# A change to a kernel

A Trainium2 kernel in Tile. Each change is traced through the code before it is run; then its result is given, and at the end why.

## The inputs

From the reference program:

~~~python
D_MODEL = 2048
BATCH = 1
SEQ = 256
DEPTH = 1
CHUNK = 64
N_MIXERS = 2
EPS = 1e-6
GLA_HEADS = 4
GLA_KEY_WIDTH = D_MODEL // 2
GLA_VAL_WIDTH = D_MODEL
GLA_DK = GLA_KEY_WIDTH // GLA_HEADS
GLA_DV = GLA_VAL_WIDTH // GLA_HEADS
GLA_GATE_RANK = 16
GLA_GATE_TEMP = 16.0
GLA_IN_WIDTH = 2 * GLA_KEY_WIDTH + 2 * GLA_VAL_WIDTH + GLA_GATE_RANK
S5_WIDTH = D_MODEL // 2
S5_GROUP = 16
S5_GROUPS = S5_WIDTH // S5_GROUP
S5_STATE = 64
S5_DT_MIN = 1e-3
S5_DT_MAX = 1e-1
S5_EIG_CLIP = -1e-4
MLP_HIDDEN = 4 * D_MODEL
N_HEADS = 8
HEAD_DIM = 128
ATTN_W = N_HEADS * HEAD_DIM
MOBA_BLOCK = 256
MOBA_TOPK = 3
MOBA_QCHUNK = 64
N_BUCKETS = 32
MAX_DISTANCE = 128
LRU_W = D_MODEL // 2
LRU_BLOCKS = 8
LRU_BW = LRU_W // LRU_BLOCKS
LRU_CONV = 4
LRU_C = 8.0
SC_W = D_MODEL // 2
SC_CONV = 3
D_FF = 4 * D_MODEL
N_BRANCH = 3
IN_SPLITS = (ATTN_W, ATTN_W, ATTN_W, LRU_W, LRU_W, SC_W, SC_W, SC_W, N_BRANCH * D_MODEL)
N_IN = sum(IN_SPLITS)
_drawn_inputs = setup_inputs
def setup_inputs(seed=0):
    out = dict(first_inputs(seed))
    for name, value in second_inputs(seed + 1).items():
        if name != "x":
            out[name + "_2"] = value
    return out
def setup_inputs(seed=0):
    import zlib
    import numpy as np
    out = dict(_drawn_inputs(seed))
    spreads = {}
    factors = {'gla_o_norm': 5.062,
     'mlp_norm': 2.989,
     'norm_mix_g_2': 2.793,
     'gate_b_2': 8.0,
     'rel_table_2': 6.578,
     'lru_ba_2': 64.0,
     'lru_bx_2': 28.693,
     'norm_mlp_g_2': 11.793,
     'final_g_2': 7.798,
     'lru_conv_b_2': 7.747}
    for name, (base, spread) in spreads.items():
        noise = np.random.default_rng([zlib.crc32(name.encode()), seed]).standard_normal(out[name].shape)
        drawn = base * np.exp(spread * noise) if base else spread * noise
        out[name] = __import__('jax').numpy.asarray(drawn.astype(out[name].dtype))
    for name, factor in factors.items():
        out[name] = (out[name] * factor).astype(out[name].dtype)
    return out
~~~

## The kernel

This version passes the check below. Parts that the changes do not touch are left out, as marked.

~~~python
import math
from contextlib import ExitStack
import numpy as np
import concourse.bass as bass
from concourse import mybir
from concourse.masks import make_identity
F32 = mybir.dt.float32
F32R = mybir.dt.float32r
AF = mybir.ActivationFunctionType
ALU = mybir.AluOpType
AX = mybir.AxisListType
D = 2048
S = 256
KB = 512
EPS = 1e-6
LOOK = 3
RAW = 3
BUDGET = 1
WARM = 8
NSLOT = 26
class Job:
    def __init__(self, w, kts, act, ev, key, need=None, pre=None, swap=False):
        self.w, self.kts, self.act, self.ev, self.key, self.swap = w, kts, act, ev, key, swap
        self.need = need or (lambda kt: ())
        self.pre = pre
def two_blocks(tc, A, out):
    nc = tc.nc
    es = ExitStack()
    with es:
        cp = es.enter_context(tc.tile_pool(name="cp", bufs=1))
        rawp = es.enter_context(tc.tile_pool(name="rawp", bufs=RAW))
        whp = es.enter_context(tc.tile_pool(name="whp", bufs=LOOK + 1))
        slp = es.enter_context(tc.tile_pool(name="slp", bufs=NSLOT))
        t2p = es.enter_context(tc.tile_pool(name="t2p", bufs=5))
        t1p = es.enter_context(tc.tile_pool(name="t1p", bufs=6))
        smp = es.enter_context(tc.tile_pool(name="smp", bufs=24))
        ps = es.enter_context(tc.tile_pool(name="ps", bufs=2, space=bass.MemoryType.PSUM))
        dr = es.enter_context(tc.tile_pool(name="dr", bufs=1, space=bass.MemoryType.DRAM))
        es.enter_context(tc.manual_schedule())
        V, ACT, PE, POOL = nc.vector, nc.scalar, nc.tensor, nc.gpsimd
        def slot(shape, dt=F32, name="s"):
            return slp.tile(shape, dt, name=name, tag="s")
        def t2(name="t2", shape=(128, 512)):
            return t2p.tile(list(shape), F32, name=name, tag="t2")
        def t1(name="t1"):
            return t1p.tile([128, 256], F32, name=name, tag="t1")
        def sm(n, name="sm"):
            return smp.tile([128, n], F32, name=name, tag="sm")
        def tpt(shape, name="tp"):
            return ps.tile(shape, F32, name=name, tag="tp", bufs=2)
        def flat(ap):
            return ap.rearrange("p a b -> p (a b)")
        active, gens = [], {}
        turn = {"now": None, "held": None}
        def start(key, gen):
            rec = [gen, None, False, key]
            gens[key] = rec
            active.append(rec)
            return rec
        def advance(rec):
            outer, turn["now"] = turn["now"], rec
            try:
                rec[1] = next(rec[0]) or 0
            except StopIteration:
                rec[2] = True
                active.remove(rec)
            turn["now"] = outer
        def done(key):
            return key in gens and gens[key][2]
        def tick():
            ready = []
            for rec in list(active):
                w = rec[1]
                if rec[2]:
                    continue
                if w is None:
                    advance(rec)
                elif isinstance(w, tuple):
                    if done(w):
                        ready.append(rec)
                elif w > 0:
                    rec[1] -= 1
                else:
                    ready.append(rec)
            for rec in ready[:BUDGET if len(active) < 5 else BUDGET + 1]:
                if not rec[2]:
                    advance(rec)
        def drain(key):
            rec = gens[key]
            while not rec[2]:
                if isinstance(rec[1], tuple):
                    drain(rec[1])
                advance(rec)
        xres = cp.tile([128, 2, D], F32, name="xres")
        cst = cp.tile([128, 128], F32, name="cst")
        ident = cst
        cols = cp.tile([128, 164], F32, name="cols")
        colA, colB = cols[:, 0:48], cols[:, 48:164]
        ones = cp.tile([128, 128], F32, name="ones")
        chm = cp.tile([128, 256], F32, name="chm")
        Dch = cp.tile([128, 8, 4], F32, name="Dch")
        hb2 = cp.tile([128, 16], F32, name="hb2")
        sp2 = cp.tile([128, 8], F32, name="sp2")
        offB = {n: sum(k for _, k in VEC_B[:i]) for i, (n, _) in enumerate(VEC_B)}
        def bc(n, kt):
            o = offB[n] + kt
            return colB[:, o:o + 1]
# ... lines 108 to 111 left out
        def plan():
            for j in jobs:
                first = len(halves)
                for g in range(0, len(j.kts), 4):
                    ks = j.kts[g:g + 4]
                    ci = len(chunks)
                    chunks.append((j, ks))
                    for h in range(0, 4, 2):
                        halves.append([j, ci, h, ks[h:h + 2], False, False])
                halves[first][4] = True
                halves[-1][5] = True
        def dma_chunk(pieces=1, between=None):
            ci = st["dma"]
# ... lines 125 to 128 left out
            raw = rawp.tile([128, 4, KB], F32, name="raw")
# ... lines 130 to 137 left out
        def split_half(hooks=(None, None)):
# ... lines 139 to 142 left out
            j, ci, h = halves[s][:3]
            while st["dma"] <= ci:
                dma_chunk()
            src = raws[ci][:, h:h + 2, :]
            wh = whp.tile([128, 2, KB], F32R, name="wh")
            wl = whp.tile([128, 2, KB], F32R, name="wl")
            whs[s] = (wh, wl)
            if ci == 0:
                for i in range(2):
# ... lines 152 to 154 left out
                    V.tensor_tensor(wl[:, i], src[:, i], wh[:, i].bitcast(F32), op=ALU.subtract)
            else:
                ACT.activation(flat(wh), flat(src), AF.Copy)
                V.tensor_tensor(flat(wl), flat(src), flat(wh.bitcast(F32)), op=ALU.subtract)
            if h == 2:
                del raws[ci]
                while st["dma"] < min(ci + RAW + 1, len(chunks)) and not st["hold"]:
                    dma_chunk()
        def mm(o, l, r, a, b):
            PE.matmul(o, l, r, start=a, stop=b)
        def swapped(s, acc, x, wh, wl, first, last):
            def long(n, i):
                mm(acc[n], wh[:, i, n * 128:(n + 1) * 128], flat(x[i]), first and i == 0, last and i == 1)
            def short(n, i):
                mm(acc[n][:, 0:256], wl[:, i, n * 128:(n + 1) * 128], x[i][:, 0, :], False, False)
# ... lines 170 to 172 left out
            elif first:
                order = [(f, n + m, i) for n in (0, 2) for f in (long, short) for m in range(2) for i in range(2)]
            else:
                order = [(f, n, i) for f in ((long, short) if s % 2 == 0 else (short, long)) for n, i in both]
            for f, n, i in order:
                f(n, i)
        def products(s, j, acc, x, wh, wl, first, last, toks=(0, 1)):
            if j.swap:
                swapped(s, acc, x, wh, wl, first, last)
            else:
                for i in range(2):
                    a, b = first and i == 0, last and i == 1
                    for t in toks:
                        xh = x[i][:, 0, t * 128:(t + 1) * 128]
                        xl = x[i][:, 1, t * 128:(t + 1) * 128]
                        mm(acc[t], xh, wh[:, i], a, False)
                        mm(acc[t], xh, wl[:, i], False, False)
                        mm(acc[t], xl, wh[:, i], False, b)
        def run():
            acc = None
            for s in range(len(halves)):
                j, ci, h, ks, is_first, is_last = halves[s]
                for k in ks:
                    for key in j.need(k):
                        drain(key)
                if is_first:
                    if j.pre:
                        j.pre()
                    acc = [ps.tile([128, KB], F32, name="acc", tag="acc", bufs=6) for _ in range(4 if j.swap else 2)]
                look = min(LOOK, 1 + s // 3)
                while st["split"] <= min(s + look, len(halves) - 1):
                    split_half()
                if s == len(halves) - 4:
                    for t in range(2):
                        j.ev.early(t)
                        for q in range(s, s + 4):
                            x = [j.act(k) for k in halves[q][3]]
                            if not halves[q][5]:
                                products(q, j, acc, x, *whs[q], False, q == s + 2, (t,))
                                continue
                            j.ev.most(acc, t)
                            wh, wl = whs[q]
                            for h in range(2):
                                c = slice(h * 256, (h + 1) * 256)
                                o = ps.tile([128, KB], F32, name="acc", tag="acc", bufs=6)[:, c]
                                products(q, j, [o, o], x, wh[:, :, c], wl[:, :, c], True, True, (t,))
                                j.ev.part(o, t, h)
                        j.ev.scale(t)
# ... lines 221 to 223 left out
                if is_last:
                    start(j.key, j.ev(acc))
                tick()
            while active:
                tick()
        def pair_transpose(src, pr, name="tp"):
            tp = tpt([128, 2, 256], name)
            for i in range(2):
                for t in range(2):
                    PE.transpose(tp[:, i, t * 128:(t + 1) * 128], src(t, 2 * pr + i), ident)
            return tp
        def act_tile(name):
            return slot([128, 2, 2, 256], F32R, name)
        def split_pair(dst, src, mul=None):
            h, l = dst[:, :, 0, :], dst[:, :, 1, :]
            if mul is None:
                ACT.activation(h, src, AF.Copy)
                V.tensor_tensor(l, src, h.bitcast(F32), op=ALU.subtract)
            else:
                ACT.activation(h, src, AF.Copy, scale=mul)
                V.scalar_tensor_tensor(l, src, mul, h.bitcast(F32), op0=ALU.mult, op1=ALU.subtract)
        def split_cols(dst, src, cols):
            for i in range(2):
                split_one(dst, src, i, cols[i])
        def split_one(dst, src, i, col):
            h, l = dst[:, i, 0, :], dst[:, i, 1, :]
            ACT.activation(h, src[:, i, :], AF.Copy, scale=col)
            V.scalar_tensor_tensor(l, src[:, i, :], col, h.bitcast(F32), op0=ALU.mult, op1=ALU.subtract)
        def split_any(d, src, pr, cols, mul):
            if cols is None:
                split_pair(d, src, mul)
            else:
                split_cols(d, src, cols[2 * pr:2 * pr + 2])
        def g_moves(full, turned):
            while turn["held"] is not None and turn["held"] is not turn["now"]:
                yield turn["held"][3]
            turn["held"] = turn["now"]
            blk = t2p.tile([128, 2, 4, 4, 32], F32, name="blk", tag="blk", bufs=1)
            for t in range(2):
                V.transpose(blk[:, t].rearrange("p f q c -> p (f q c)"), full(t))
            to = turned.rearrange("p f (t q c) -> p f t q c", t=2, q=4)
            fr = blk.rearrange("p t f q c -> p f t q c")
            for a in range(4):
                yield 0
                for z in range(4):
                    o, i = to[32 * z:32 * z + 32, :, :, a, :], fr[32 * a:32 * a + 32, :, :, z, :]
                    if z % 2:
                        ACT.activation(o, i, AF.Copy)
                    else:
                        V.tensor_copy(o, i)
            turn["held"] = None
        def g_turn(full, name, b, cols, mul, rest=1):
            turned = slot([128, 4, 256], F32, "turned")
            yield from g_moves(full, turned)
            for pr in range(2):
                if rest or not pr:
                    yield 0
                d = T[name, 2 * b + pr] = act_tile("a")
                split_any(d, turned[:, 2 * pr:2 * pr + 2, :], pr, cols, mul)
        def g_split(full, name, b, cols=None, mul=None):
            if b < (2 if name == "o1" else 3):
                yield from g_turn(full, name, b, cols, mul)
                return
            def src(t, i):
                return full(t)[:, i * 128:(i + 1) * 128]
# ... lines 289 to 291 left out
            for pr in range(2):
                d = T[name, 2 * b + pr] = act_tile("a")
                split_any(d, tps[pr], pr, cols, mul)
                if pr == 0:
                    yield 0
        def g_sum(acc, dst):
            for n in range(4):
                r = t1("right")
                ACT.activation(r, acc[n][:, 256:512], AF.Copy)
                V.tensor_tensor(dst[:, n, :], acc[n][:, 0:256], r, op=ALU.add)
        def g_rows_cols(acc, dst, cols=None):
            rows = []
            for t in range(2):
                y = t2("rows")
                if cols is None:
                    ACT.activation(y, acc[t], AF.Copy)
                elif t == 0:
                    ACT.activation(y, acc[t], AF.Copy, scale=cols[:, t:t + 1])
                else:
                    V.tensor_scalar(y, acc[t], cols[:, t:t + 1], None, op0=ALU.mult)
                rows.append(y)
            yield 0
            yield from g_moves(lambda t: rows[t], dst)
        def over4(ap):
            return ap[:, None, :].to_broadcast([128, 4, 256])
        def g_bcast(dst, cols):
            dgs = []
            for t in range(2):
                dg = t1("diag")[:, 0:128]
                V.tensor_scalar(dg, ident, cols[:, t:t + 1], None, op0=ALU.mult)
                dgs.append(dg)
            yield 1
            tp = tpt([128, 256], "rb")
            for t in range(2):
                mm(tp[:, t * 128:(t + 1) * 128], ones, dgs[t], True, True)
            yield 0
            V.tensor_copy(dst, tp)
# ... lines 329 to 341 left out
        def xblk(t, b):
            return xres[:, t, b * KB:(b + 1) * KB]
        def xsub(t, b, i):
            return xres[:, t, b * KB + i * 128:b * KB + (i + 1) * 128]
        def sumsq(ss, t, b):
            junk = t2("junk")
            ACT.activation(junk, xblk(t, b), AF.Square, accum_out=ss[:, t, b:b + 1])
        def total(dst, ss):
            V.tensor_reduce(dst, ss, axis=AX.X, op=ALU.add)
        T = {}
        def keep(name, n):
            T[name] = cp.tile([128, n], F32, name=name)
            return T[name]
        def stats(name):
            T[name] = cp.tile([128, 2, 4], F32, name=name)
            return T[name]
# ... lines 358 to 360 left out
        def load_x(b):
            nc.sync.dma_start(xres[:, :, b * KB:(b + 1) * KB], xd[:, :, b * KB:(b + 1) * KB])
        def load_xt(b, k0=0, k1=4, q=nc.sync):
            if b < 2 and k0 == 0:
                T["xt", b] = slot([128, 4, 256], F32, "xt")
            elif b >= 2:
                T["xt", b] = T["xt", b - 2]
            q.dma_start(T["xt", b][:, k0:k1, :], xtd[:, 4 * b + k0:4 * b + k1, :])
        def prep_xt(b):
            for pr in range(2):
                d = T["x1", 2 * b + pr] = act_tile("a")
                for i in range(2):
                    split_one(d, T["xt", b][:, 2 * pr:2 * pr + 2, :], i, colA[:, 4 * b + 2 * pr + i:4 * b + 2 * pr + i + 1])
                    yield 0
        def prep_x(name, b, cols):
            yield from g_split(lambda t: xblk(t, b), name, b, cols=cols)
        def acts(name):
            return lambda k: T[name, k // 2][:, k % 2]
        def x_need(name):
            return lambda k: ((name, k // 4),) if k >= 4 else ()
        rs1 = keep("rs1", 2)
        rs1h = keep("rs1h", 2)
        R1 = keep("R1", 256)
        R1q = keep("R1q", 256)
        def g_rs1():
# ... lines 386 to 398 left out
            V.tensor_scalar(rs1h, rs1, 0.5, None, op0=ALU.mult)
            yield from g_bcast(R1, rs1)
            V.tensor_scalar(R1q, R1, 1.0 / 16.0, None, op0=ALU.mult)
        def ev_q(hf):
            def f(acc):
                q = T["qT", hf] = slot([128, 4, 256], F32, "qT")
                if hf:
                    yield from g_rows_cols(acc, q)
                else:
                    g_sum(acc, q)
                yield ("rs1",)
                V.tensor_tensor(q, q, over4(R1q), op=ALU.mult)
            return f
        def pre_glow():
            wgl = T["wgl"] = t1p.tile([128, 16, 16], F32, name="wgl", tag="t1")
            wgu = T["wgu"] = slot([96, 1024], F32, "wgu")
            nc.sync.dma_start(wgl, w_in[:, 6144:6160].rearrange("(k p) n -> p k n", p=128))
            for i in range(6):
                nc.sync.dma_start(wgu[16 * i:16 * i + 16, :], A["gla_w_gate_up"][0])
            start(("glow",), g_glow())
        def g_glow():
# ... lines 420 to 446 left out
            E = T["E"] = [slot([128, 4, 256], F32, "E") for _ in range(2)]
            U = [slot([128, 4, 256], F32, "U") for _ in range(2)]
# ... lines 449 to 485 left out
            for hf in range(2):
                V.tensor_tensor(E[hf], E[hf], over4(R1), op=ALU.mult)
                yield 0
        def ev_k(hf):
            def f(acc):
                k = T["kT", hf] = slot([128, 4, 256], F32, "kT")
                yield from g_rows_cols(acc, k)
                yield ("glow",)
                V.tensor_tensor(k, k, T["E"][hf], op=ALU.mult)
            return f
        def ev_v(h):
            def f(acc):
                T["v", h] = slot([128, 2, KB], F32, "v")
                ACT.activation(T["v", h][:, 0, :], acc[0], AF.Copy, scale=rs1[:, 0:1])
                V.tensor_scalar(T["v", h][:, 1, :], acc[1], rs1[:, 1:2], None, op0=ALU.mult)
                start(("head", h), g_head(h))
                yield 0
            return f
        def g_head(h):
# ... lines 505 to 509 left out
            P = t2("P", (128, 384))
# ... lines 511 to 513 left out
            for c in (3, 2, 1, 0):
                r0 = 64 * (c % 2)
                base = 0 if c < 2 else 128
                o = sc[r0:r0 + 64, base + 64 * c:base + 256]
                for i in range(2):
                    mm(o, kT[:, k0 + i, 64 * c:64 * c + 64], qc[i][:, 64 * c:256], i == 0, i == 1)
                if c:
# ... lines 521 to 524 left out
                    qc = [nq[:, i, :] for i in range(2)]
                yield 1 if c else 0
            V.tensor_copy(P[0:64, 0:384], sc[0:64, 0:384])
            V.tensor_copy(P[64:128, 64:256], sc[64:128, 64:256])
# ... lines 529 to 534 left out
            for t in range(2):
                po = tpt([128, KB], "po")
                mm(po, P[:, t * 128:(t + 1) * 128], v[:, 0, :], True, t == 0)
                if t == 1:
                    mm(po, P[:, 256:384], v[:, 1, :], False, True)
                junk = t2("junk")
                ACT.activation(junk, po, AF.Square, accum_out=so[:, t:t + 1])
# ... lines 542 to 547 left out
        def ev_r(h):
            def f(acc):
                drain(("head", h))
                oh, cc = T["oh", h], T[f"cc{h}"]
                gt = []
                for t in range(2):
                    th = t2("th")
                    ACT.activation(th, acc[t], AF.Tanh, scale=rs1h[:, t:t + 1])
                    V.scalar_tensor_tensor(oh[:, t, :], th, 1.0, oh[:, t, :], op0=ALU.add, op1=ALU.mult)
                    V.scalar_tensor_tensor(oh[:, t, :], acc[t], cc[:, t:t + 1], oh[:, t, :], op0=ALU.mult, op1=ALU.mult)
                yield 1
                yield from g_split(lambda t: oh[:, t, :], "o1", h,
                                   cols=[bc("o_norm", i) for i in range(4)])
            return f
        def norm_tail(ss, n, name, cols):
            for t in range(2):
                sumsq(ss, t, n)
            yield 0
            yield from prep_x(name, n, cols)
        def finish_norm(key, ss, names):
            def g():
                tot = sm(2, "tot")
                total(tot, ss)
                rsqrt(names[0], tot, D, "n")
                V.tensor_tensor(names[1], names[0], names[0], op=ALU.mult)
                yield 0
            start(key, g())
        def ev_out1(n):
            def f(acc):
                for t in range(2):
                    V.tensor_tensor(xblk(t, n), acc[t], xblk(t, n), op=ALU.add)
                yield 0
                yield from norm_tail(T["ss2"], n, "x2", [bc("mlp_norm", 4 * n + i) for i in range(4)])
                if n == 3:
                    finish_norm("rs2", T["ss2"], (T["rs2"], T["rs2q"]))
            return f
        def job(w, c0, nk, act, ev, key, need=None, pre=None, swap=False):
            jobs.append(Job(w[:, c0:c0 + KB], list(range(nk)), act, ev, key, need, pre, swap))
        X1 = acts("x1")
        nx1 = x_need("x1")
        job(w_in, 0, 16, X1, ev_q(0), ("q", 0), nx1, swap=True)
        job(w_in, KB, 16, X1, ev_q(1), ("q", 1), pre=pre_glow)
        for hf in range(2):
            job(w_in, 1024 + hf * KB, 16, X1, ev_k(hf), ("k", hf))
        for h in range(4):
            job(w_in, 2048 + h * KB, 16, X1, ev_v(h), ("v", h))
        for h in range(4):
            job(w_in, 4096 + h * KB, 16, X1, ev_r(h), ("r", h))
        for n in range(4):
            job(A["gla_w_out"][0], n * KB, 16, acts("o1"), ev_out1(n), ("out1", n), lambda k: (("r", k // 4),))
        stats("ss2"), keep("rs2", 2), keep("rs2q", 2)
        def mlp(tag, w_up, w_down, xname, xkeys, rskey, rsq, ev_last):
            for hf in range(2):
                for jn in range(8):
                    def ev(acc, hf=hf, jn=jn):
                        ys = []
                        for t in range(2):
                            y = t2("up")
                            ACT.activation(y, acc[t], AF.Relu)
                            V.tensor_tensor(y, y, acc[t], op=ALU.mult)
                            ys.append(y)
                        yield 0
                        yield from g_turn(lambda t: ys[t], (tag, hf), jn, None, None, 0)
                    job(w_up, hf * 4096 + jn * KB, 16, acts(xname), ev, (tag + "up", hf, jn),
                        (lambda k: ((xkeys, k // 4),)) if hf == 0 and jn == 0 else None)
                for n in range(4):
                    def lhs(k, hf=hf):
                        return T[(tag, hf), k // 2][:, k % 2]
                    if hf == 0:
                        def ev(acc, n=n):
                            drain(rskey)
                            for t in range(2):
                                V.scalar_tensor_tensor(xblk(t, n), acc[t], rsq[:, t:t + 1], xblk(t, n), op0=ALU.mult, op1=ALU.add)
                            yield 0
                    else:
                        ev = ev_last(n)
                    job(w_down[hf * 4096:(hf + 1) * 4096, :], n * KB, 32, lhs, ev, (tag + "dn", hf, n),
                        (lambda k, hf=hf: ((tag + "up", hf, k // 4),)) if n == 0 else None,
                        pre=pre_dn.get((tag, hf, n)))
        def bcast(dst, ap, n):
            POOL.dma_start(dst, bass.AP(tensor=ap.tensor, offset=ap.offset, ap=[[0, 128], [1, n]]))
        pre_dn = {}
        def pre_fn():
            T["fn"] = [slot([128, 1024], F32, "fn") for _ in range(2)]
            for i in range(2):
                bcast(T["fn"][i], A["final_norm"][i * 1024:(i + 1) * 1024], 1024)
        pre_dn["m1", 1, 0] = pre_fn
        stats("ss3"), stats("ss4"), keep("r1", 2), keep("r12", 2), keep("r12s", 2), keep("r12q", 2)
        T["R12"] = R1
        def g_r12():
            tot, tot2, r2 = sm(2, "tot3"), sm(2, "tot4"), sm(2, "r2")
            r1 = T["r1"]
            total(tot, T["ss3"])
            total(tot2, T["ss4"])
            rsqrt(r1, tot, D, "r1")
            V.tensor_tensor(tot2, tot2, r1, op=ALU.mult)
            V.tensor_tensor(tot2, tot2, r1, op=ALU.mult)
            rsqrt(r2, tot2, D, "r2")
            V.tensor_tensor(T["r12"], r1, r2, op=ALU.mult)
            V.tensor_scalar(T["r12q"], T["r12"], float(128 ** -0.5), None, op0=ALU.mult)
            V.tensor_tensor(T["r12s"], T["r12"], T["r12"], op=ALU.mult)
            yield from g_bcast(T["R12"], T["r12"])
        def ev_last1(n):
            def f(acc):
                for t in range(2):
                    V.scalar_tensor_tensor(xblk(t, n), acc[t], T["rs2q"][:, t:t + 1], xblk(t, n), op0=ALU.mult, op1=ALU.add)
                for t in range(2):
                    sumsq(T["ss3"], t, n)
                    V.tensor_tensor(xblk(t, n), xblk(t, n), T["fn"][n // 2][:, (n % 2) * KB:(n % 2 + 1) * KB], op=ALU.mult)
                yield 0
                yield from norm_tail(T["ss4"], n, "x3", [bc("norm_mix", 4 * n + i) for i in range(4)])
                if n == 3:
                    start(("r12",), g_r12())
            return f
        mlp("m1", A["mlp_w_up"][0], A["mlp_w_down"][0], "x2", "out1", "rs2", T["rs2q"], ev_last1)
        w2 = A["w_in_2"][0]
        X3 = acts("x3")
        r12 = T["r12"]
        def scol(j, kt):
            o = 16 + 8 * j + kt
            return colA[:, o:o + 1]
        def rows_scaled(acc, name, dst=None):
            drain(("r12",))
            d = dst if dst is not None else slot([128, 2, KB], F32, name)
            for t in range(2):
                ACT.activation(d[:, t, :], acc[t], AF.Copy, scale=r12[:, t:t + 1])
            return d
        def ev_cols(name, scale):
            def f(acc):
                drain(("r12",))
                d = T[name] = slot([128, 4, 256], F32, "col")
                yield from g_rows_cols(acc, d, T[scale])
            return f
        def ev_sx(b):
            def f(acc):
                bs, cx = T["sb", b], T["sc", b]
                xs = slot([128, 4, 256], F32, "xs")
                g_sum(acc, xs)
                yield ("sc", b)
                yield ("sb", b)
                V.tensor_tensor(flat(cx), flat(cx), flat(xs), op=ALU.mult)
                yield 0
                for c in range(4):
                    kt = 4 * b + c
                    y, u = xs[:, c, :], cx[:, c, :]
                    V.tensor_scalar(y, u, scol(2, kt), None, op0=ALU.mult)
                    V.scalar_tensor_tensor(y[:, 1:], u[:, 0:255], scol(1, kt), y[:, 1:], op0=ALU.mult, op1=ALU.add)
                    V.scalar_tensor_tensor(y[:, 2:], u[:, 0:254], scol(0, kt), y[:, 2:], op0=ALU.mult, op1=ALU.add)
                    V.tensor_tensor(y, y, bs[:, c, :], op=ALU.mult)
                    yield 0
                for p in range(2):
                    d = T["yc", 2 * b + p] = act_tile("yc")
                    ACT.activation(d[:, :, 0, :], xs[:, 2 * p:2 * p + 2, :], AF.Copy)
                yield 0
                for p in range(2):
                    d = T["yc", 2 * b + p]
                    V.tensor_tensor(d[:, :, 1, :], xs[:, 2 * p:2 * p + 2, :], d[:, :, 0, :].bitcast(F32), op=ALU.subtract)
            return f
        def pre_lru():
            T["wa"] = slot([128, 8, 128], F32, "wa")
            T["wx"] = slot([128, 8, 128], F32, "wx")
            POOL.dma_start(T["wa"], A["lru_wa_2"][0].rearrange("g i j -> i g j"))
            POOL.dma_start(T["wx"], A["lru_wx_2"][0].rearrange("g i j -> i g j"))
        def g_lruconst():
            V.tensor_scalar(hb2[:, 0:8], colB[:, offB["ba"]:offB["ba"] + 8], 0.5, None, op0=ALU.mult)
            V.tensor_scalar(hb2[:, 8:16], colB[:, offB["bx"]:offB["bx"] + 8], 0.5, None, op0=ALU.mult)
            lam = colB[:, offB["lam"]:offB["lam"] + 8]
            e, s, q, p = sm(8, "le"), sm(8, "ls"), sm(8, "lq"), sm(8, "lp")
            ACT.activation(e, lam, AF.Abs)
            ACT.activation(e, e, AF.Exp, scale=-1.0)
            yield 0
            V.tensor_scalar(s, e, 2.0, None, op0=ALU.add)
            V.reciprocal(s, s)
            V.tensor_tensor(s, s, e, op=ALU.mult)
            V.tensor_tensor(q, s, s, op=ALU.mult)
            V.tensor_scalar(p, q, 2.0 / 17.0, 2.0 / 15.0, op0=ALU.mult, op1=ALU.add)
            for c in (13, 11, 9, 7, 5, 3, 1):
                V.tensor_tensor(p, p, q, op=ALU.mult)
                V.tensor_scalar(p, p, 2.0 / c, None, op0=ALU.add)
                if c % 4 == 1:
                    yield 0
            V.tensor_tensor(p, p, s, op=ALU.mult)
            V.tensor_scalar(q, lam, -1.0, 0.0, op0=ALU.mult, op1=ALU.max)
            V.tensor_tensor(p, p, q, op=ALU.add)
            V.tensor_scalar(sp2, p, 2.0, None, op0=ALU.mult)
            yield 0
        def ev_xr(b):
            def f(acc):
                xs = slot([128, 4, 256], F32, "xs")
                g_sum(acc, xs)
                yield ("r12",)
                V.tensor_tensor(xs, xs, over4(T["R12"]), op=ALU.mult)
                xc = T["xc", b] = slot([128, 4, 256], F32, "xc")
                for c in range(4):
                    kt = 4 * b + c
                    u, y = xs[:, c, :], xc[:, c, :]
                    V.tensor_scalar(y, u, bc("cw3", kt), bc("cb", kt), op0=ALU.mult, op1=ALU.add)
                    for d in (1, 2, 3):
                        V.scalar_tensor_tensor(y[:, d:], u[:, 0:256 - d], bc(f"cw{3 - d}", kt), y[:, d:],
                                               op0=ALU.mult, op1=ALU.add)
                    yield 0
                yield ("lc",)
                tq = T["tq", b] = slot([128, 4, 256], F32, "tq")
                iv = T["iv", b] = slot([128, 4, 256], F32, "iv")
                for c in range(4):
                    kt = 4 * b + c
                    g = tpt([128, 2, 256], "gate")
                    mm(g[:, 0, :], T["wa"][:, kt, :], xc[:, c, :], True, True)
                    mm(g[:, 1, :], T["wx"][:, kt, :], xc[:, c, :], True, True)
                    yield 0
                    tr, ti = t1("tr"), t1("ti")
                    ACT.activation(tr, g[:, 0, :], AF.Tanh, scale=0.5, bias=hb2[:, kt:kt + 1])
                    ACT.activation(ti, g[:, 1, :], AF.Tanh, scale=0.5, bias=hb2[:, 8 + kt:9 + kt])
                    ACT.activation(tq[:, c, :], tr, AF.Tanh, scale=sp2[:, kt:kt + 1], bias=sp2[:, kt:kt + 1])
                    yield 0
                    V.scalar_tensor_tensor(xc[:, c, :], ti, 1.0, xc[:, c, :], op0=ALU.add, op1=ALU.mult)
                    V.tensor_scalar(tr, tq[:, c, :], 1.0, None, op0=ALU.add)
                    V.reciprocal(iv[:, c, :], tr)
                    yield 0
                yield 0
                ACT.activation(flat(tq), flat(tq), AF.Sqrt)
                yield 0
                for c in range(4):
                    V.tensor_tensor(tq[:, c, :], tq[:, c, :], iv[:, c, :], op=ALU.mult)
                    V.tensor_tensor(tq[:, c, :], tq[:, c, :], xc[:, c, :], op=ALU.mult)
                    V.tensor_scalar(iv[:, c, :], iv[:, c, :], 2.0, -1.0, op0=ALU.mult, op1=ALU.add)
                    V.tensor_tensor_scan(xc[:, c, :], iv[:, c, :], tq[:, c, :], 0.0, op0=ALU.mult, op1=ALU.add)
                    yield 0
            return f
        def ev_gr(b):
            def f(acc):
                gs = slot([128, 4, 256], F32, "gs")
                g_sum(acc, gs)
                yield ("r12",)
                V.tensor_tensor(gs, gs, over4(T["R12"]), op=ALU.mult)
                yield 0
                th = slot([128, 4, 256], F32, "gth")
                ACT.activation(flat(th), flat(gs), AF.Square)
                yield 0
                V.tensor_scalar(flat(th), flat(th), 0.044715, 1.0, op0=ALU.mult, op1=ALU.add)
                V.tensor_tensor(flat(th), flat(th), flat(gs), op=ALU.mult)
                yield 0
                ACT.activation(flat(th), flat(th), AF.Tanh, scale=float(math.sqrt(2.0 / math.pi)))
                yield 0
                V.scalar_tensor_tensor(flat(gs), flat(th), 1.0, flat(gs), op0=ALU.add, op1=ALU.mult)
                yield ("xr", b)
                xc = T["xc", b]
                V.scalar_tensor_tensor(flat(gs), flat(gs), 0.5, flat(xc), op0=ALU.mult, op1=ALU.mult)
                yield 0
                for p in range(2):
                    d = T["yl", 2 * b + p] = act_tile("yl")
                    ACT.activation(d[:, :, 0, :], gs[:, 2 * p:2 * p + 2, :], AF.Copy)
                yield 0
                for p in range(2):
                    d = T["yl", 2 * b + p]
                    V.tensor_tensor(d[:, :, 1, :], gs[:, 2 * p:2 * p + 2, :], d[:, :, 0, :].bitcast(F32), op=ALU.subtract)
            return f
        def gate_jobs(w_o, gcol, gi, j, ylhs, yneed, first, last):
            key = (gi, j)
            def pre():
                T["gb", key] = t2p.tile([128, KB], F32, name="gb", tag="gb", bufs=2)
                bcast(T["gb", key], A["gate_b_2"][0, gcol + j * KB:gcol + (j + 1) * KB], KB)
            def ev_g(acc):
                drain(("r12",))
                th = []
                for t in range(2):
                    z = t2("gz")
                    V.scalar_tensor_tensor(z, acc[t], r12[:, t:t + 1], T["gb", key], op0=ALU.mult, op1=ALU.add)
                    th.append(z)
                T["th", key] = th
                yield 0
                for t in range(2):
                    ACT.activation(th[t], th[t], AF.Tanh, scale=0.5)
            def ev_y(acc):
                drain(("g", key))
                th = T["th", key]
                if first:
                    T["m", j] = slot([128, 2, KB], F32, "m")
                m = T["m", j]
                for t in range(2):
                    if first:
                        V.scalar_tensor_tensor(m[:, t, :], th[t], 1.0, acc[t], op0=ALU.add, op1=ALU.mult)
                    else:
                        V.scalar_tensor_tensor(th[t], th[t], 1.0, acc[t], op0=ALU.add, op1=ALU.mult)
                        V.tensor_tensor(m[:, t, :], m[:, t, :], th[t], op=ALU.add)
                if last:
                    yield 1
                    yield from g_split(lambda t: m[:, t, :], "mt", j, mul=0.5)
                else:
                    yield 0
            job(w2, 8192 + gcol + j * KB, 16, X3, ev_g, ("g", key), pre=pre)
            job(w_o, j * KB, 8, ylhs, ev_y, ("y", key), yneed)
        def pre_bias():
            rt = sm(8, "rt")[0:32, :]
# ... lines 842 to 844 left out
            def g():
                yield 2
                tb = tpt([128, 384], "tb")
                mm(tb[0:8, :], rt, oh, True, True)
                row = t2("brow", (8, 384))
                V.tensor_copy(row[:, 0:256], tb[0:8, 0:256])
                V.memset(row[:, 256:384], -3.0e38)
                scr = dr.tile([8, 384], F32, name="scr")
                scr2 = dr.tile([128, 3072], F32, name="scr2")
# ... lines 854 to 858 left out
        def pre_tz():
            drain(("bias",))
            T["tz"] = []
            scr = T["scr"]
            for p in range(4):
                z = slot([128, 2, 384], F32, "tz")
                o = scr.offset + 2 * p * 384
                POOL.dma_start(z[:, :, 0:128], bass.AP(tensor=scr.tensor, offset=o + 255, ap=[[3071, 128], [384, 2], [1, 128]]))
                POOL.dma_start(z[:, :, 128:384], bass.AP(tensor=scr.tensor, offset=o + 127, ap=[[3071, 128], [384, 2], [1, 256]]))
                T["tz"].append(z)
        def ev_av(b):
            def f(acc):
                v = rows_scaled(acc, "av")
                T["av", b] = v
                T["ya", 2 * b], T["ya", 2 * b + 1] = act_tile("ya"), act_tile("ya")
                for i in range(4):
                    start(("att", 4 * b + i), g_att(4 * b + i))
                yield 0
            return f
        def g_att(h):
# ... lines 879 to 886 left out
            s = tpt([128, KB], "as")
            mm(s[:, 0:128], qT[:, i, 0:128], kT[:, i, 0:128], True, True)
            mm(s[:, 128:384], qT[:, i, 128:256], kT[:, i, 0:256], True, True)
            yield 0
            p = t2("ap", (128, 384))
# ... lines 892 to 904 left out
                PE.transpose(tp[:, c * 128:(c + 1) * 128], p[:, (0, 128, 256)[c]:(128, 256, 384)[c]], ident)
            pt = t2("pt", (128, 384))
            yield 0
            ACT.activation(pt, tp, AF.Copy)
            yield 0
            o = tpt([128, 256], "ao")
            hs = slice(i * 128, (i + 1) * 128)
            mm(o[:, 0:256], v[:, 0, hs], pt[:, 0:256], True, False)
            mm(o[:, 128:256], v[:, 1, hs], pt[:, 256:384], False, True)
            yield 0
            ACT.activation(d[:, 0, :], o, AF.Copy)
            V.tensor_tensor(d[:, 1, :], o, d[:, 0, :].bitcast(F32), op=ALU.subtract)
        def need3(k):
            return (("m1dn", 1, k // 4),)
        for b in range(2):
            job(w2, 5120 + b * KB, 16, X3, ev_cols(("sb", b), "r12"), ("sb", b), need3 if b == 0 else None,
                pre=pre_bias if b == 0 else lambda: start(("lc",), g_lruconst()))
            job(w2, 6144 + b * KB, 16, X3, ev_cols(("sc", b), "r12s"), ("sc", b))
            job(w2, 7168 + b * KB, 16, X3, ev_sx(b), ("sx", b), pre=pre_lru if b else None, swap=True)
        for b in range(2):
            job(w2, 3072 + b * KB, 16, X3, ev_xr(b), ("xr", b), swap=True)
            job(w2, 4096 + b * KB, 16, X3, ev_gr(b), ("gr", b), swap=True)
        for j in range(4):
            gate_jobs(A["w_sc_o_2"][0], 4096, "c", j, acts("yc"), lambda k: (("sx", k // 4),), True, False)
        for b in range(2):
            job(w2, 0 + b * KB, 16, X3, ev_cols(("aq", b), "r12q"), ("aq", b), pre=pre_tz if b == 0 else None)
            job(w2, 1024 + b * KB, 16, X3, ev_cols(("ak", b), "r12"), ("ak", b))
            job(w2, 2048 + b * KB, 16, X3, ev_av(b), ("av", b))
        for j in range(4):
            gate_jobs(A["w_lru_o_2"][0], 2048, "b", j, acts("yl"), lambda k: (("xr", k // 4), ("gr", k // 4)), False, False)
        for j in range(4):
            gate_jobs(A["w_attn_o_2"][0], 0, "a", j, acts("ya"),
                      lambda k: (("av", k // 4), ("att", k)), False, True)
        stats("ss5"), keep("rs5", 2), keep("rs5q", 2)
        def ev_out2(n):
            def f(acc):
                for t in range(2):
                    V.scalar_tensor_tensor(xblk(t, n), xblk(t, n), T["r1"][:, t:t + 1], acc[t], op0=ALU.mult, op1=ALU.add)
                yield 0
                yield from norm_tail(T["ss5"], n, "x5", [bc("norm_mlp", 4 * n + i) for i in range(4)])
                if n == 3:
                    finish_norm("rs5", T["ss5"], (T["rs5"], T["rs5q"]))
            return f
        for n in range(4):
            job(A["w_out_2"][0], n * KB, 16, acts("mt"), ev_out2(n), ("out2", n), lambda k: (("y", ("a", k // 4)),))
        def pre_fg():
            T["fg"] = [slot([128, 1024], F32, "fg") for _ in range(2)]
            for i in range(2):
                bcast(T["fg"][i], A["final_g_2"][i * 1024:(i + 1) * 1024], 1024)
# ... lines 954 to 956 left out
        def ev_last2(n):
            def fgb():
                return T["fg"][n // 2][:, (n % 2) * KB:(n % 2 + 1) * KB]
            def add(acc, t):
                V.scalar_tensor_tensor(xblk(t, n), acc[t], T["rs5q"][:, t:t + 1], xblk(t, n), op0=ALU.mult, op1=ALU.add)
            def f(acc):
                for t in range(2):
                    add(acc, t)
                yield 0
                for t in range(2):
                    sumsq(T["ss6"], t, n)
                yield 0
                for t in range(2):
                    V.tensor_tensor(xblk(t, n), xblk(t, n), fgb(), op=ALU.mult)
            def early(t):
                pre = T["pre6", t] = sm(1, "pre6")
                total(pre, T["ss6"][:, t, 0:3])
                V.tensor_scalar(pre, pre, 1.0 / D, EPS, op0=ALU.mult, op1=ALU.add)
            def most(acc, t):
                V.scalar_tensor_tensor(xblk(t, n), acc[t], T["rs5q"][:, t:t + 1], xblk(t, n), op0=ALU.mult, op1=ALU.add)
            def part(o, t, h):
# ... lines 978 to 983 left out
                if h:
                    xg = T["xg", t] = t1("xg")
                    for i in range(2):
                        pre = T["pre6", t]
                        v = T["pre6", t] = sm(1, "v6")
                        V.scalar_tensor_tensor(v, T["sq6", t, i], 1.0 / D, pre, op0=ALU.mult, op1=ALU.add)
                        if i == 0:
                            V.tensor_tensor(xg, x, fgb()[:, 256:512], op=ALU.mult)
# ... lines 992 to 1013 left out
        ACT.activation(sp2[:, 0:1], ones[:, 0:1], AF.Copy)
        dma_chunk(4, between=lambda p: load_xt(0, p + 1, p + 2) if p in (1, 2) else None)
        load_xt(1, 0, 2)
        dma_chunk(2, between=lambda p: load_xt(1, 2, 4) if p == 0 else None)
        V.memset(chm, 1.0)
        V.memset(chm.rearrange("p (c s) -> p c s", s=64)[:, :, 0:1], 0.0)
        warm = tpt([128, 128], "warm")
        for i in range(WARM):
            mm(warm, ones, ones, True, True)
        for p in range(2):
            T["x1", p] = act_tile("a")
        def first(k):
            split_one(T["x1", k // 2], T["xt", 0][:, k - k % 2:k - k % 2 + 2, :], k % 2, colA[:, k:k + 1])
        st["hold"] = True
        split_half((lambda: first(0), lambda: first(1)))
        split_half((lambda: first(2), lambda: first(3)))
# ... lines 1030 to 1032 left out
        for b in range(1, 4):
            def late(b=b):
                if b > 1:
                    yield 2 * b - 3
                yield from prep_xt(b)
                if b == 1:
                    load_xt(3)
# ... lines 1040 to 1042 left out
_INS = ["x", "gla_norm", "gla_w_in", "gla_w_gate_up", "gla_b_gate", "gla_o_norm", "gla_w_out", "mlp_norm",
# ... lines 1044 to 1047 left out
VEC_B = [("mlp_norm", 16), ("o_norm", 4), ("norm_mix", 16), ("norm_mlp", 16), ("cw0", 8), ("cw1", 8), ("cw2", 8),
         ("cw3", 8), ("cb", 8), ("ba", 8), ("bx", 8), ("lam", 8)]
VECS = ["gla_norm", "sc_conv_w_2", "gla_b_gate", "mlp_norm", "gla_o_norm", "norm_mix_g_2", "norm_mlp_g_2",
        "lru_conv_w_2", "lru_conv_b_2", "lru_ba_2", "lru_bx_2", "lru_lambda_2"]
def laid_out(host):
    cols = [host[n].reshape(-1, 128).T for n in VECS]
    return {"x_t": np.ascontiguousarray(host["x"][0].T), "c_cols": np.ascontiguousarray(np.concatenate(cols, axis=1))}
def constants():
    onehot = np.zeros((32, 384), np.float32)
    for i in range(256):
        n = 255 - i
        b = n if n < 16 else min(31, 16 + int(math.log(n / 16) / math.log(8) * 16 + 1e-9))
        onehot[b, i] = 1.0
    return {"c_onehot": onehot}
def kernel(**inputs):
    import concourse.bacc as _bacc
    import concourse.tile as _tile
    from concourse.bass_utils import run_bass_kernel_spmd as _run
    nc = _bacc.Bacc("TRN2", target_bir_lowering=False, num_devices=1)
    arrays, aps = {}, {}
    host = {n: np.ascontiguousarray(inputs[n]) for n in _INS}
    host.update(laid_out(host))
    host.update(constants())
    host = {n: a for n, a in host.items() if n not in VECS}
    for n, a in host.items():
        arrays[f"in_{n}"] = a
        aps[n] = nc.dram_tensor(f"in_{n}", a.shape, mybir.dt.from_np(a.dtype), kind="ExternalInput").ap()
    out = nc.dram_tensor("out_0", (1, S, D), F32, kind="ExternalOutput").ap()
# ... lines 1076 to 1080 left out
~~~

## The check

Each version is built for the chip and then run in the instruction-level simulator with its race detector on. The run must end, and the outputs must be finite and agree with the reference within bounds. A version can fail by a data race, a semaphore race, a deadlock, NaN or inf, wrong values, a read of memory that it has not written, or a refusal by the build. The simulator fills memory that was never written with NaN and refuses most reads of bytes that still belong to an earlier tile. Tile gives a tile its slot at its first write; tiles of one tag take their slots in the order in which the code first writes them, while other ready work may be reordered; a deadlock over slots is found when the kernel is built.

## Change 1, to the kernel above

~~~diff
--- before.py
+++ after.py
@@ -65,7 +65,10 @@
                 rec[2] = True
                 active.remove(rec)
             turn["now"] = outer
+        MOVE = ("move",)
         def done(key):
+            if key == MOVE:
+                return turn["held"] is None
             return key in gens and gens[key][2]
         def tick():
             ready = []
@@ -86,6 +89,13 @@
                 if not rec[2]:
                     advance(rec)
         def drain(key):
+            if key == MOVE:
+                while turn["held"] is not None:
+                    r = turn["held"]
+                    if isinstance(r[1], tuple):
+                        drain(r[1])
+                    advance(r)
+                return
             rec = gens[key]
             while not rec[2]:
                 if isinstance(rec[1], tuple):
@@ -256,7 +266,7 @@
                 split_cols(d, src, cols[2 * pr:2 * pr + 2])
         def g_moves(full, turned):
             while turn["held"] is not None and turn["held"] is not turn["now"]:
-                yield turn["held"][3]
+                yield MOVE
             turn["held"] = turn["now"]
             blk = t2p.tile([128, 2, 4, 4, 32], F32, name="blk", tag="blk", bufs=1)
             for t in range(2):
@@ -633,7 +643,6 @@
                 bcast(T["fn"][i], A["final_norm"][i * 1024:(i + 1) * 1024], 1024)
         pre_dn["m1", 1, 0] = pre_fn
         stats("ss3"), stats("ss4"), keep("r1", 2), keep("r12", 2), keep("r12s", 2), keep("r12q", 2)
-        T["R12"] = R1
         def g_r12():
             tot, tot2, r2 = sm(2, "tot3"), sm(2, "tot4"), sm(2, "r2")
             r1 = T["r1"]
@@ -646,7 +655,7 @@
             V.tensor_tensor(T["r12"], r1, r2, op=ALU.mult)
             V.tensor_scalar(T["r12q"], T["r12"], float(128 ** -0.5), None, op0=ALU.mult)
             V.tensor_tensor(T["r12s"], T["r12"], T["r12"], op=ALU.mult)
-            yield from g_bcast(T["R12"], T["r12"])
+            yield from g_bcast(R1, T["r12"])
         def ev_last1(n):
             def f(acc):
                 for t in range(2):
@@ -682,7 +691,7 @@
             def f(acc):
                 bs, cx = T["sb", b], T["sc", b]
                 xs = slot([128, 4, 256], F32, "xs")
-                g_sum(acc, xs)
+                yield from g_rows_cols(acc, xs)
                 yield ("sc", b)
                 yield ("sb", b)
                 V.tensor_tensor(flat(cx), flat(cx), flat(xs), op=ALU.mult)
@@ -736,7 +745,7 @@
                 xs = slot([128, 4, 256], F32, "xs")
                 g_sum(acc, xs)
                 yield ("r12",)
-                V.tensor_tensor(xs, xs, over4(T["R12"]), op=ALU.mult)
+                V.tensor_tensor(xs, xs, over4(R1), op=ALU.mult)
                 xc = T["xc", b] = slot([128, 4, 256], F32, "xc")
                 for c in range(4):
                     kt = 4 * b + c
@@ -776,10 +785,9 @@
             return f
         def ev_gr(b):
             def f(acc):
+                drain(("r12",))
                 gs = slot([128, 4, 256], F32, "gs")
-                g_sum(acc, gs)
-                yield ("r12",)
-                V.tensor_tensor(gs, gs, over4(T["R12"]), op=ALU.mult)
+                yield from g_rows_cols(acc, gs, r12)
                 yield 0
                 th = slot([128, 4, 256], F32, "gth")
                 ACT.activation(flat(th), flat(gs), AF.Square)
@@ -920,10 +928,10 @@
             job(w2, 5120 + b * KB, 16, X3, ev_cols(("sb", b), "r12"), ("sb", b), need3 if b == 0 else None,
                 pre=pre_bias if b == 0 else lambda: start(("lc",), g_lruconst()))
             job(w2, 6144 + b * KB, 16, X3, ev_cols(("sc", b), "r12s"), ("sc", b))
-            job(w2, 7168 + b * KB, 16, X3, ev_sx(b), ("sx", b), pre=pre_lru if b else None, swap=True)
+            job(w2, 7168 + b * KB, 16, X3, ev_sx(b), ("sx", b), pre=pre_lru if b else None)
         for b in range(2):
             job(w2, 3072 + b * KB, 16, X3, ev_xr(b), ("xr", b), swap=True)
-            job(w2, 4096 + b * KB, 16, X3, ev_gr(b), ("gr", b), swap=True)
+            job(w2, 4096 + b * KB, 16, X3, ev_gr(b), ("gr", b))
         for j in range(4):
             gate_jobs(A["w_sc_o_2"][0], 4096, "c", j, acts("yc"), lambda k: (("sx", k // 4),), True, False)
         for b in range(2):
~~~

### Trace

1. Hunks in order.
 - `MOVE = ("move",)` in `done`: true when `turn["held"] is None`.
 - `drain(MOVE)`: advances the holder until it lets go.
 - `g_moves` yields `MOVE` in place of the holder's key. It touches tag `blk` (bufs=1).
 - `T["R12"] = R1` goes. `g_r12` and `ev_xr` name `R1` directly.
 - `ev_sx` takes `g_rows_cols(acc, xs)` for `g_sum`: tag `t2` (bufs=5) in place of `t1`, and `blk`.
 - `ev_gr` drains r12, then takes `g_rows_cols(acc, gs, r12)`. The multiply by R12 goes.
 - The `sx` and `gr` jobs lose `swap=True`: two `acc` tiles instead of four.

2. Does any reader of `T["R12"]` remain? The printed readers were `g_bcast` in `g_r12`, `ev_xr` and `ev_gr`. The first two now name `R1`, which is the same tile, and the third has no such read. Closed on the printed lines.

3. Can the `MOVE` wait lock the generators? A holder inside `g_moves` yields only 0, so `drain(MOVE)` advances it through `for a in range(4)` to `turn["held"] = None`. If two waiters become ready in one tick, the second finds `held` set and yields `MOVE` again. A holder does not call `drain` inside `g_moves`, so it is not re-entered while running. Each new `blk` is first written after the code has issued all sixteen copies out of the old one. Nothing fails here.

4. Are the values of the unswapped jobs right? `products` with `swap=False` gives `acc[t]` of [128 tokens, 512]. `g_moves` takes 32x32 `V.transpose` blocks and puts quadrant `a` of the token rows into columns `(t q c)` at q=a, and block z of the features onto partitions 32z. That is the feature-major form `g_sum` gave. For `gr`, `cols[:, t:t+1]` scales each token row by r12, which equals the former multiply by R12 across columns. `r12 = T["r12"]` is written by the drained `g_r12`. In `ev_sx`, neither form scales. The values agree.

5. PSUM: the unswapped jobs take two `acc` tiles, and `acc` is read only in the generator's first advance. `tick` gives that advance at once, since `w is None` goes to `advance(rec)`. There is less pressure on the six banks than before.

6. Tag `t2`: how long do the two `rows` live? They are written in the first advance, then comes `yield 0`, and the transposes that read them come only at the second advance. That one is under `ready[:BUDGET if len(active) < 5 else BUDGET + 1]`, with BUDGET 1 and `ready` in the order of `active`. Formerly `g_sum` read PSUM into a slot in the first advance and kept no `t2`. The question is how many rows wait at once.

7. Ticks by hand. A job of 16 k-tiles has 4 chunks, so 8 halves and 8 ticks. Let tick 0 be the end of job sb0. A column turn takes 5 advances after its first.
 - sb0 is done at tick 5; sc0 starts at 8 and is done at 13.
 - sx0 starts at 16, transposes at 17, ends its moves at 21, then passes `("sc", 0)`, `("sb", 0)`, the product, four c steps and two tails, done at 29.
 - lc starts at 17 behind sx0 and advances again only from 30 to 35.
 - sb1 starts at 24 and sc1 at 32: four `t2` rows are live, which fits in five.
 - sb1 transposes at 36 and is done at 40. sx1 starts at 40: rows of sc1 and sx1, four again.
 - sc1 runs 41 to 45. sx1 runs 46 to 58.

8. The next jobs.
 - xr0 starts at 48, with its first advance ending at `yield ("r12",)`.
 - gr0 starts at 56 and writes two rows. `active` is then sx1, xr0, gr0.
 - From tick 59, xr0 stands first in `ready`. It needs 4 conv advances (59 to 62), one to `yield ("lc",)` (63), twelve for the gates (64 to 75), two around Sqrt (76, 77), four for the scan (78 to 81) and the end at 82.
 - xr1 starts at 64. gr1 starts at 72 and writes two more rows: four live, none transposed.
 - `active` is xr0, gr0, xr1, gr1: four, so the budget stays 1. gr0 cannot have its second advance before xr0 ends.

9. Does a `drain` help gr0 or xr0 sooner? The jobs xr, gr and ("g", ("c", 0)) pass no `need`. `ev_gr` drains only r12, long done. The first `need` after them is `(("sx", k // 4),)` in the following y job, and sx is done. So no drain.

10. Tick 80 ends job ("g", ("c", 0)). Its `ev_g` has `w is None`, so it runs in the loop of `tick`, before any of `ready`. It writes `z = t2("gz")` twice. Live in `t2`: gr0 two, gr1 two, the first `gz` is the fifth, and the second `gz` is the sixth of five slots. Both `gz` stay live until `ev_y` reads `th[t]`. The second `gz` is a `V.scalar_tensor_tensor` that must wait for a row of gr0 or gr1 to be released. Those rows are released by `V.transpose(blk[:, t]...)`, which the code issues later on the same engine.

11. A correction to the budget in step 10: with `ev_g` active there are five generators, so two advance in that tick, xr0 and gr0. gr0's transposes therefore come in tick 80 itself, yet still after both `gz` writes, because the `None` branch runs inside the first loop. The order stands.

12. Is the order binding? The context has `tc.manual_schedule()`, so the code's order is taken as the order on VectorE. The Trainium skill states that VectorE's queue is strict FIFO. The sixth write waits at the head of that queue for transposes behind it. If the builder moved the transposes forward, the wait would clear; the printed lines give nothing that does so.

13. Could earlier ticks be off? Parts of `pre_bias` and `run` are left out and are not guessed at. A generator left from there would only delay xr0 and gr0, unless it lifted the count to five. The margin is gr0's second advance near tick 83, against 80.

14. Other engine rules: `V.transpose` writes SBUF from SBUF `t2` tiles, and the ACT and V copies of `acc` read PSUM as in `ev_cols`. No new operand kind appears.

15. Weighing: values, names and the `MOVE` lock hold. The fault met first is the `t2` tag: six live tiles over five slots once `ev_g` of gate c0 is issued while the rows of gr0 and gr1 wait behind xr0. The forecast is a slot deadlock found when the kernel is built. The remaining doubt is the tick count and whether the builder reorders.

Verdict before the run: it deadlocks (chance of passing: 21 in 100).

### Result

The version deadlocked.

~~~text
DeadlockException: Deadlock detected!
Tile gb_10613 (needed by I-10614, InstDMACopy from kernel.py::638) is waiting for a slot of tag 'gb' (without tag= or offset=, a tile's tag is its name) of pool 't2p' (bufs=2); all of that tag's slots are held by gb_10097, gb_10363.
Tile gz_10259 (needed by I-10260, InstTensorScalarPtr from kernel.py::823) is waiting for a slot of tag 't2' of pool 't2p' (bufs=5); all of that tag's slots are held by gz_10257, rows_10090, rows_10092, rows_9702, rows_9704.
Tile raw_10274 (needed by I-10275, InstDMACopy from kernel.py::145) is waiting for a slot of tag 'raw' (without tag= or offset=, a tile's tag is its name) of pool 'rawp' (bufs=3); all of that tag's slots are held by raw_10147, raw_10184, raw_10223.
If the tiles on a line above must be live at the same time, raise bufs= for their tag or give some of them another tag.
  line 1084, in kernel: with _tile.TileContext(nc) as tc:
~~~

## Trying a fix

Step 10 found this fault: gz_10259 is the second `gz` of gate c0, and its five holders are gz_10257 plus rows_9702, 9704, 10090 and 10092, the four rows of gr0 and gr1. The gb and raw lines follow from that wait. The rows need earlier transposes.

~~~diff
--- before.py
+++ after.py
@@ -310,5 +310,5 @@
                 ACT.activation(r, acc[n][:, 256:512], AF.Copy)
                 V.tensor_tensor(dst[:, n, :], acc[n][:, 0:256], r, op=ALU.add)
-        def g_rows_cols(acc, dst, cols=None):
+        def g_rows_cols(acc, dst, cols=None, now=False):
             rows = []
             for t in range(2):
@@ -321,5 +321,8 @@
                     V.tensor_scalar(y, acc[t], cols[:, t:t + 1], None, op0=ALU.mult)
                 rows.append(y)
-            yield 0
+            if now:
+                drain(MOVE)
+            else:
+                yield 0
             yield from g_moves(lambda t: rows[t], dst)
         def over4(ap):
@@ -788,5 +791,5 @@
                 drain(("r12",))
                 gs = slot([128, 4, 256], F32, "gs")
-                yield from g_rows_cols(acc, gs, r12)
+                yield from g_rows_cols(acc, gs, r12, now=True)
                 yield 0
                 th = slot([128, 4, 256], F32, "gth")
~~~

Each gr job now issues both transposes in its first advance, so its rows have no later reader and gate c0 needs two of five slots. No space is added. gr0 holds `blk` until gr1 drains its moves, and gr1 holds it until roughly tick 107, before aq0 at 128. The remaining risk is a second deadlock over the 26 slots of tag s or later t2 users, whose left-out lines hide part of the count. Chance of passing: 80 in 100.

The patched version passed the check.

The run confirms that both transposes can be issued in `ev_gr`'s first advance and that the build then ends; it does not verify the tick counts, and the patched version was not run on a chip. The patch cures the fault and keeps the change whole. It gives up the pause between the `gr` rows and their transposes, and makes gr1 push out gr0's remaining moves. A sixth `t2` slot was not tried.

## Why change 1 failed

Tag `t2` has `bufs=5`, and a slot comes free only after its tile's last access, for the `rows` and `gz` here a read, which under `tc.manual_schedule()` stays where the code issued it. A write that exceeds `bufs` therefore cannot wait for a reader that the code issues later on the same engine. Before the change `ev_gr` was protected because `g_sum` emptied `acc` into a slot and held no `t2` tile.

On a chip. The build stops while the instructions are being ordered, so no program exists and nothing reaches a chip.

The trace in hindsight. Step 10 decided it, with step 11's order. Step 13 is false where it says "The margin is gr0's second advance near tick 83, against 80": with five generators active two advance, so gr0's second advance falls in tick 80, after both `gz` writes, as step 11 had found. Step 8's "gr0 cannot have its second advance before xr0 ends" falls to the same correction. The first result settles the doubt of step 12, since nothing moved the transposes forward, and that of step 13, since the left-out lines did not empty the slots. The patched version passed, so the check found no second fault behind this one.

To carry over. When a change makes a generator that is served oldest first hold pooled tiles across a `yield`, count the tiles of that tag live when each later generator makes its first advance, including those that run ahead of the ready list, and check that the readers which free the slot it needs do not themselves wait, by queue order or by data, behind the write that exceeds `bufs`.
